# A change to a kernel

A Trainium2 kernel in Tile for eight cores. Each change is traced through the code before it is run; then its result is given, and at the end why.

## The inputs

From the reference program:

~~~python
D_MODEL = 1024
BATCH = 1
SEQ = 256
DEPTH = 1
GRID_W = 64
CTX_LEN = 256
EPS = 1e-6
GLA_HEADS = 4
GLA_DK = 64
GLA_DV = 128
GLA_RANK = 16
GLA_TAU = 16.0
GLA_CHUNK = 64
GLA_QK_W = GLA_HEADS * GLA_DK
GLA_V_W = GLA_HEADS * GLA_DV
MLA_HEADS = 8
MLA_Q_RANK = 256
MLA_KV_RANK = 128
MLA_NOPE = 64
MLA_ROPE = 32
MLA_V = 64
MLA_QK = MLA_NOPE + MLA_ROPE
MLA_SCALE = MLA_QK ** -0.5
ROPE_BASE = 10000.0
Q_BLOCK = 128
N_EXPERTS = 32
TOP_K = 4
D_FF = 1024
SWIGLU_LIMIT = 7.0
SWIGLU_ALPHA = 1.702
IN_SPLITS = (GLA_QK_W, GLA_QK_W, GLA_V_W, GLA_V_W, GLA_RANK, GLA_RANK,
             MLA_Q_RANK, MLA_KV_RANK, MLA_ROPE, D_MODEL, D_MODEL)
D_IN = sum(IN_SPLITS)
kernel_name = "hybrid_gla_mla_moe_diffusion_block"
~~~

The reference program's inputs, by name, type and shape, before any split over the cores:

~~~text
x: bfloat16 [1, 256, 1024]
c: bfloat16 [1, 1024]
ctx: bfloat16 [1, 256, 1024]
c_ctx: bfloat16 [1024]
w_mod: bfloat16 [1, 1024, 6144]
b_mod: bfloat16 [1, 6144]
g_pre_mix: bfloat16 [1, 1024]
g_post_mix: bfloat16 [1, 1024]
g_pre_ffn: bfloat16 [1, 1024]
g_post_ffn: bfloat16 [1, 1024]
w_in: bfloat16 [1, 1024, 4032]
gla_w_a2_f: bfloat16 [1, 16, 256]
gla_b_a_f: bfloat16 [1, 256]
gla_w_a2_b: bfloat16 [1, 16, 256]
gla_b_a_b: bfloat16 [1, 256]
gla_g_norm: bfloat16 [1, 128]
mla_g_q: bfloat16 [1, 256]
mla_w_uq: bfloat16 [1, 256, 768]
mla_g_kv: bfloat16 [1, 128]
mla_w_uk: bfloat16 [1, 128, 512]
mla_w_uv: bfloat16 [1, 128, 512]
w_br_gla: bfloat16 [1, 512, 1024]
w_br_mla: bfloat16 [1, 512, 1024]
w_out: bfloat16 [1, 1024, 1024]
router_w: bfloat16 [1, 1024, 32]
router_b: bfloat16 [1, 32]
w_gate: bfloat16 [1, 32, 1024, 1024]
b_gate: bfloat16 [1, 32, 1024]
w_up: bfloat16 [1, 32, 1024, 1024]
b_up: bfloat16 [1, 32, 1024]
w_down: bfloat16 [1, 32, 1024, 1024]
b_down: bfloat16 [1, 32, 1024]
~~~

## The kernel

This version passes the check below. Parts that the changes do not touch are left out, as marked.

~~~python
import numpy as np
import ml_dtypes
import concourse.bass as bass
from concourse import mybir
DBG = False
DBGN = []
F32 = mybir.dt.float32
BF = mybir.dt.bfloat16
ACTF = mybir.ActivationFunctionType
OP = mybir.AluOpType
AX = mybir.AxisListType
G = [list(range(8))]
ALL = ("core_a", "core_b", "hbm")
EPS = 1e-6
GR = (9, 4, 4, 1)
WB = 25
WARM = 10
WARM2 = 3
INFL = 3
C = 128
def input_shard_spec():
    return {
# ... lines 23 to 43 left out
CN = ["ident", "Tf", "Tb", "Uf", "Ub", "Vf", "Vb", "ones", "iota", "one", "sel"]
# ... lines 45 to 69 left out
def _same():
    i = np.arange(128)
    return ((i[:, None] % 32) == (i[None, :] % 32)).astype(np.float32)
def _bsel():
    m = np.zeros((32, 4, 2, 128), np.float32)
    for j in range(4):
        for hf in range(2):
            for q in range(4):
                m[j * 8 + 2 * q + hf, j, hf, q * 32 : q * 32 + 32] = 1.0
    m = m.reshape(32, 1024)
    return np.concatenate([m, m]).astype(ml_dtypes.bfloat16)
# ... lines 81 to 94 left out
def _pairmask():
    m = np.zeros((8, 8), np.float32)
    for r in range(8):
        m[r, 2 * (r // 2)] = 1.0
        m[r, 2 * (r // 2) + 1] = 1.0
    return m
def kernel(tc, ins, outs):
    nc = tc.nc
    V, S, T, P = nc.vector, nc.scalar, nc.tensor, nc.gpsimd
# ... lines 104 to 109 left out
    def dbg(name, ap):
        if DBG:
            d = nc.dram_tensor("dbg_" + name, list(ap.shape), ap.dtype)
            DBGN.append("dbg_" + name)
            nc.scalar.dma_start(out=d[:] if hasattr(d, "__getitem__") else d, in_=ap)
    from contextlib import ExitStack
    st = ExitStack()
    order = ExitStack()
    ORD = mybir.EngineType
    with st:
# ... lines 120 to 123 left out
        def psum(shape, dt=F32):
            return ps.tile(shape, dt, tag="b", name="psb")
        cc2 = pp.tile([128, 2], BF, name="cc2")
        S.preload_act_table_set("natural_log_exp_and_others")
        cst = pp.tile([128, len(CN) * 128], BF, name="cst")
        K = {n: cst[:, i * 128 : (i + 1) * 128] for i, n in enumerate(CN)}
        def after(a, b):
            tc.add_manual_dep(
                a.ins, b.ins.name,
                mybir.DependencyInfo(mybir.DependencyClass.NoSync, mybir.DependencyReason.DATA),
                reason="order on the engine",
            )
        def gate_on(d, trig, why="leaves the DMA queues to the exchange"):
            tc.add_manual_dep(
                d.ins, trig.ins.name,
                mybir.DependencyInfo(mybir.DependencyClass.Sync, mybir.DependencyReason.DATA),
                reason=why,
            )
        wt = {}
        stream = []
        def gu_stream(e):
            for h in range(4):
                stream.append(("w_gate", e, h))
                stream.append(("w_up", e, h))
        def d_stream(e):
            for h in range(4):
                stream.append(("w_down", e, h))
        gu_stream(0)
        for e in range(3):
# ... lines 153 to 156 left out
        def feed(n, trig=None):
            for i_ in range(n):
                if not stream:
                    return
                k, e, h = stream.pop(0)
                w = wp.tile([128, 8, 256], BF, tag="w", name="w")
                src = ins[k][0, e].rearrange("(k p) f -> p k f", p=128)
                last = not stream
                d = nc.sync.dma_start(out=w[:, 0 : 5 if last else 8, :], in_=src[:, 0 : 5 if last else 8, h * 256 : h * 256 + 256])
                if trig is not None and i_ == 0:
                    gate_on(d, trig)
                if len(issued) >= INFL:
                    gate_on(d, issued[-INFL], "bounded number of weight loads in flight")
                issued.append(d)
                if last:
                    nc.sync.dma_start(out=w[:, 5:8, :], in_=src[:, 5:8, h * 256 : h * 256 + 256])
                wt[(k, e, h)] = w
        vec = pp.tile([128, 96], F32, name="vec")
        mod2 = pp.tile([128, 32], F32, name="mod2")
        bc = pp.tile([128, 4, 256], F32, name="bc")
        bgu = pp.tile([128, 64], F32, name="bgu")
        bdn = pp.tile([4, 1024], BF, name="bdn")
        same = pp.tile([128, 128], F32, name="same")
        X = pp.tile([128, 2, 1024], BF, name="X")
        x1 = pp.tile([128, 256], F32, name="x1")
        cw = pp.tile([128, 2, 4], F32, name="cw")
        ones1 = pp.tile([1, 128], BF, name="ones1")
        V.memset(ones1[:], 1.0)
        acts = [pp.tile([128, 8, C], BF, name="act%d" % i) for i in range(2)]
        zrow = pp.tile([1, 512], BF, name="zrow")
        epsc = pp.tile([128, 1], F32, name="epsc")
        V.memset(epsc[:], EPS)
        lnsc = pp.tile([128, 1], F32, name="lnsc")
# ... lines 190 to 194 left out
        xin = ap_.tile([128, 4, 1024], BF, name="xin")
        hxT = mp.tile([128, 8, 512], BF, name="hxT")
        oK2, oQ, oK, oV, oG, oL, oZ = 0, 64, 128, 192, 256, 320, 448
        W = mp.tile([128, 8, 704], BF, name="W")
        wm = ap_.tile([128, 2048], BF, name="wm")
        wm2 = mp.tile([128, 4096], BF, name="wm2")
        vst = ap_.tile([128, 128], BF, name="vst")
        vst2 = pp.tile([64, 128], BF, name="vst2")
        wbr = pp.tile([128, 8, 128], BF, name="wbr")
        wout = pp.tile([128, 1024], BF, name="wout")
        rw = pp.tile([128, 8, 32], BF, name="rw")
        rb = pp.tile([1, 32], BF, name="rb")
        xown = pp.tile([128, 256], BF, name="xown")
# ... lines 208 to 215 left out
        VO = {}
# ... lines 217 to 220 left out
        warm = ap_.tile([128, 512], BF, name="warm")
# ... lines 222 to 225 left out
        ec = mp.tile([128, 2], F32, name="ec")
# ... lines 227 to 229 left out
        scl = mp.tile([128, 2], BF, name="scl")
        V.tensor_tensor(scl[:], cc2[:], ec[:], OP.mult)
        pmod = psum([128, 32])
        for j in range(16):
            T.matmul(pmod[:, 2 * j : 2 * j + 2], wm[:, j * 128 : j * 128 + 128], scl[:], start=True, stop=True)
        m1 = mp.tile([128, 32], F32, name="m1")
        m1_done = V.tensor_copy(m1[:], pmod[:])
        m1a = mp.tile([128, 8, 32], F32, name="m1a")
        def gather(dst, src, pat="R p f -> S p R f", srcs=None, form="repeat", dsts=None):
            dsts = dsts or [dst]
            with tc.collective(replica_groups=G, shared_outs=dsts, sems=1) as cc:
                (r,) = cc.sems
                inc = 0
                for (d_, s_, *p_) in srcs or [(dst, src)]:
                    pt_ = p_[0] if p_ else pat
                    inc += cc.remote_dma_broadcast_einops(d_, s_, remote_sem=r, sizes={"b": 2} if "(b p)" in pt_ else None, **{form: pt_})
                cc.wait_inc(r, inc, acquire=dsts)
            return cc.last_trigger
# ... lines 248 to 250 left out
        def wld(o, n, src):
            d = nc.sync.dma_start(out=W[:, :, o : o + n], in_=win[:, :, src])
            if o == oL:
                gate_on(d, m1_done)
        P.memset(W[:, :, oL + 48 : oL + 64], 0.0)
        wld(oL, 16, bass.ds(pid * 16 + 1568, 16))
        wld(oL + 16, 16, bass.ds(pid * 16 + 1824, 16))
        wld(oL + 32, 16, bass.ds(pid * 16 + 1696, 16))
        wld(oL + 64, 32, slice(1536, 1568))
        wld(oL + 96, 32, slice(1952, 1984))
        wld(oK, 64, bass.ds(h_ * 64 + 256, 64))
        wld(oV, 64, bass.ds(pid * 64 + 512, 64))
        wld(oQ, 64, bass.ds(h_ * 64, 64))
        wld(oG, 64, bass.ds(pid * 64 + 1024, 64))
        P.tensor_copy(W[:, :, oK2 : oK2 + 64], W[:, :, oK : oK + 64])
        wa2 = mp.tile([128, 128], BF, name="wa2")
        V.memset(wa2[64:128, :], 0.0)
        after(nc.gpsimd.dma_start(out=wa2[64:80, 0:64], in_=ins["gla_w_a2_f"][0]), trig1)
        after(nc.gpsimd.dma_start(out=wa2[80:96, 64:128], in_=ins["gla_w_a2_b"][0]), trig1)
        after(nc.gpsimd.dma_start(out=wa2[96:97, 0:64], in_=ins["gla_b_a_f"][:]), trig1)
        after(nc.gpsimd.dma_start(out=wa2[96:97, 64:128], in_=ins["gla_b_a_b"][:]), trig1)
        wuq = mp.tile([128, 2, 96], BF, name="wuq")
        after(nc.gpsimd.dma_start(out=wuq[:], in_=ins["mla_w_uq"][0].rearrange("(k p) c -> p k c", p=128)), trig1)
        wuk = mp.tile([128, 64], BF, name="wuk")
        after(nc.gpsimd.dma_start(out=wuk[:], in_=ins["mla_w_uk"][0]), trig1)
        wuv = mp.tile([128, 64], BF, name="wuv")
        after(nc.gpsimd.dma_start(out=wuv[:], in_=ins["mla_w_uv"][0]), trig1)
        nc.sync.dma_start(out=cst[:, 128:], in_=cst_d[:, 128:])
        rope = mp.tile([128, 2, 256], F32, name="rope")
        nc.sync.dma_start(out=rope[64:96].rearrange("p a b -> p (a b)"), in_=rope_d[:])
        gn = mp.tile([128, 64], BF, name="gn")
        after(nc.gpsimd.dma_start(out=gn[:], in_=ins["gla_g_norm"][0:1, :].to_broadcast([128, 64])), trig1)
        pm = mp.tile([128, 8], F32, name="pm")
        nc.sync.dma_start(out=pm[:], in_=pm_d[bass.ds(pid, 1), :].to_broadcast([128, 8]))
        wld(oZ, 128, bass.ds(pid * 128 + 1984, 128))
        wld(oZ + 128, 128, bass.ds(pid * 128 + 3008, 128))
        nc.sync.dma_start(out=wm2[:, 0:2048], in_=ins["w_mod"][0][:, 2048:4096])
        bsel = pp.tile([64, 4, 2, 128], BF, name="bsel")
        late = [
            (wm2[:, 2048:4096], ins["w_mod"][0][:, 4096:6144]),
            (wbr[0:64, :, :], ins["w_br_gla"][0].rearrange("(k p) c -> p k c", p=64)),
            (wbr[64:128, :, :], ins["w_br_mla"][0].rearrange("(k p) c -> p k c", p=64)),
            (wout[:], ins["w_out"][0]),
            (bsel[:].rearrange("p a b c -> p (a b c)"), bsel_d[:]),
            (vst2[0:32, :], ins["b_gate"][0].rearrange("e (f p) -> (e f) p", p=128)),
            (vst2[32:64, :], ins["b_up"][0].rearrange("e (f p) -> (e f) p", p=128)),
            (same[:], same_d[:]),
        ]
        for q in range(4):
            for b in range(2):
                late.append((
                    xown[q * 32 + b * 16 : q * 32 + b * 16 + 16, :],
                    ins["x"][0][bass.ds(pid * 16 + b * 128, 16), q * 256 : q * 256 + 256],
                ))
        late.append((rw[:], ins["router_w"][0].rearrange("(k p) c -> p k c", p=128)))
        late.append((rb[:], ins["router_b"][:]))
        late.append((bdn[:], ins["b_down"][0]))
        def late_loads(n, trig=None):
            for _ in range(min(n, len(late))):
                o_, i_ = late.pop(0)
                d_ = nc.sync.dma_start(out=o_, in_=i_)
                if trig is not None:
                    gate_on(d_, trig)
                    trig = None
        pv = psum([128, 128], BF)
        T.transpose(pv[:], vst[:], K["ident"])
        vec_c = V.tensor_copy(vec[:], pv[:, 0:96])
        pw_ = psum([128, 512])
        for i in range(4):
            T.matmul(pw_[:], warm[:, 0:128], warm[:], start=i == 0, stop=i == 3)
        modc = mp.tile([128, 32], F32, name="modc")
        V.tensor_reduce(modc[:], m1a[:].rearrange("p r f -> p f r"), AX.X, OP.add)
        bm = vec[:, 0:16].unsqueeze(2).to_broadcast([128, 16, 2])
        V.tensor_tensor(modc[:].rearrange("p (j x) -> p j x", x=2), modc[:].rearrange("p (j x) -> p j x", x=2), bm, OP.add)
        avec = mp.tile([128, 8, 2], F32, name="avec")
        gpm = vec[:, VO["g_pre_mix"] : VO["g_pre_mix"] + 8]
        V.scalar_tensor_tensor(avec[:], modc[:, 16:32].rearrange("p (j x) -> p j x", x=2), 1.0, gpm.unsqueeze(2).to_broadcast([128, 8, 2]), OP.add, OP.mult)
        dbg("modc", modc[:])
        ss = mp.tile([128, 4], F32, name="ss")
        junk = ap_.tile([128, 1024], BF, name="junk")
        junk2 = ap_.tile([128, 1024], BF, name="junk2")
        for b in range(4):
            if b % 2 == 0:
                S.activation(junk[:], xin[:, b, :], ACTF.Square, accum_out=ss[:, b : b + 1])
            else:
                sq_ = V.scalar_tensor_tensor(junk2[:], xin[:, b, :], 1.0, xin[:, b, :], OP.mult, OP.mult, accum_out=ss[:, b : b + 1])
        after(vec_c, sq_)
        rstd = mp.tile([128, 4], F32, name="rstd")
        def rsq(out, in_, n):
            S.activation(out, in_, ACTF.Ln, scale=1.0 / n, bias=epsc[0 : out.shape[0], :])
            S.activation(out, out, ACTF.Exp, scale=-0.5)
        dg = ap_.tile([128, 4, 128], BF, name="dg")
        for i in range(2):
            rsq(rstd[:, 2 * i : 2 * i + 2], ss[:, 2 * i : 2 * i + 2], 1024.0)
            for b in (2 * i, 2 * i + 1):
                V.tensor_scalar(dg[:, b, :], K["ident"], rstd[:, b : b + 1], None, OP.mult)
        for kt in range(8):
            pt = psum([128, 512])
            for b in range(4):
                T.matmul(pt[:, b * 128 : b * 128 + 128], xin[:, b, kt * 128 : kt * 128 + 128], dg[:, b, :], start=True, stop=True)
            V.tensor_scalar(hxT[:, kt, 0:256], pt[:, 0:256], avec[:, kt, 0:1], modc[:, 2 * kt : 2 * kt + 1], OP.mult, OP.add)
            S.activation(hxT[:, kt, 256:512], pt[:, 256:512], ACTF.Identity, scale=avec[:, kt, 1:2], bias=modc[:, 2 * kt + 1 : 2 * kt + 2])
        dbg("hxT", hxT[:])
        plat = psum([128, 512])
        pzt = [psum([128, 192]) for _ in range(4)]
        for kt in range(8):
            T.matmul(plat[:], W[:, kt, oL : oL + 128], hxT[:, kt, :], start=kt == 0, stop=kt == 7)
            for b in (2, 3, 0, 1):
                n = 192 if b < 2 else 128
                T.matmul(pzt[b][:, 0:n], hxT[:, kt, b * 128 : b * 128 + 128], W[:, kt, oK : oK + n], start=kt == 0, stop=kt == 7)
        ax.close()
        gx = ExitStack()
        gp_ = gx.enter_context(tc.sbuf_pool(name="mid", bufs=1, reuse_waits="tile"))
        order.enter_context(tc.manual_schedule(engines={ORD.SP, ORD.PE, ORD.DVE, ORD.Activation}))
        zaT = gp_.tile([128, 512], BF, name="zaT")
        P.memset(zaT[96:128, :], 1.0)
        lsrc = mp.tile([48, 512], BF, name="lsrc")
        ls_done = V.tensor_copy(lsrc[:], plat[0:48, :])
        S.activation(zaT[64:96, :], plat[64:96, :], ACTF.Copy)
        krT = gp_.tile([128, 512], BF, name="krT")
        S.activation(krT[64:96, :], plat[96:128, :], ACTF.Copy)
        latT = gp_.tile([128, 2, 256], BF, name="latT")
        ckvT = gp_.tile([128, 512], BF, name="ckvT")
        gp = "R p f -> S (R p) f"
        tl = gather(None, None, dsts=[latT[:], ckvT[:]], srcs=[
            (ckvT[:], lsrc[16:32, :], gp),
            (latT[:, 0, :], lsrc[0:16, 0:256], gp),
            (latT[:, 1, :], lsrc[32:48, 0:256], gp)])
        late_loads(4, ls_done)
        feed(3)
        for _ in range(GR[0] - 3):
            late_loads(3)
            feed(1)
        late_loads(99)
        pl = psum([128, 512])
        for b in range(4):
            T.matmul(pl[:, b * 128 : b * 128 + 128], zaT[64:128, b * 128 : b * 128 + 128], wa2[64:128, :], start=True, stop=True)
        la = gp_.tile([128, 4, 128], BF, name="la")
        lt = gp_.tile([128, 512], F32, name="lt")
        S.activation(lt[:], pl[:], ACTF.Abs)
        S.activation(lt[:], lt[:], ACTF.Exp, scale=-1.0)
        S.activation(lt[:], lt[:], ACTF.Ln, bias=1.0)
        zt = gp_.tile([128, 4, 128], BF, name="zt")
        gate = gp_.tile([128, 2, 64], F32, name="gate")
        zgs = gp_.tile([128, 2, 64], F32, name="zgs")
        for b in range(4):
            V.tensor_copy(zt[:, b, :], pzt[b][:, 0:128])
        for b in range(2):
            V.tensor_copy(zgs[:, b, :], pzt[b][:, 128:192])
        qT = gp_.tile([128, 256], BF, name="qT")
        kT = gp_.tile([128, 256], BF, name="kT")
        pqk = []
        for o in (oQ, oK2):
            pz = psum([128, 256])
            for kt in range(8):
                T.matmul(pz[:], W[:, kt, o : o + 128], hxT[:, kt, 0:256], start=kt == 0, stop=kt == 7)
            pqk.append(pz)
        V.scalar_tensor_tensor(la[:].rearrange("p b c -> p (b c)"), pl[:], 0.0, lt[:], OP.min, OP.subtract)
        S.activation(qT[0:64, :], pqk[0][0:64, :], ACTF.Copy, scale=0.125)
        S.activation(kT[0:64, :], pqk[1][0:64, :], ACTF.Copy, scale=16.0)
        V.tensor_scalar(kT[64:128, :], pqk[0][64:128, :], 16.0, None, OP.mult)
        V.tensor_scalar(qT[64:128, :], pqk[1][64:128, :], 0.125, None, OP.mult)
        dbg("zt", zt[:])
        dbg("qT", qT[:])
        dbg("la", la[:])
        pc = psum([128, 256])
        for b in range(2):
            for d, tn in ((0, "Tf"), (1, "Tb")):
                T.matmul(pc[d * 64 : d * 64 + 64, b * 128 : b * 128 + 128], la[:, b, d * 64 : d * 64 + 64], K[tn], start=True, stop=True)
        pr = psum([128, 512])
        def rmm(ob, d, srcs):
            for i, (mn, sb) in enumerate(srcs):
                T.matmul(pr[:, ob * 128 + d * 64 : ob * 128 + d * 64 + 64], K[mn], la[:, sb, d * 64 : d * 64 + 64], start=i == 0, stop=i == len(srcs) - 1)
        for b in range(2):
            rmm(b, 0, [("Uf", b)])
            rmm(b, 1, [("Ub", b)])
        rmm(2, 0, [("Vf", 2), ("ones", 3)])
        rmm(2, 1, [("Vb", 2)])
        rmm(3, 0, [("Vf", 3)])
        rmm(3, 1, [("Vb", 3), ("ones", 2)])
        er = gp_.tile([128, 4, 2, 64], F32, name="er")
        S.activation(er[:].rearrange("p a b c -> p (a b c)"), pr[:], ACTF.Exp)
        ecum = gp_.tile([128, 256], F32, name="ecum")
        einv = gp_.tile([128, 256], F32, name="einv")
        S.activation(ecum[:], pc[:], ACTF.Exp)
        S.activation(einv[:], pc[:], ACTF.Exp, scale=-1.0)
        kend = gp_.tile([128, 4, 2, 64], BF, name="kend")
        V.tensor_tensor(kend[:], er[:], zt[:, :, 0:64].unsqueeze(2).to_broadcast([128, 4, 2, 64]), OP.mult)
        prot = psum([128, 256])
        T.matmul(prot[64:96, :], K["sel"][64:96, 64:96], krT[64:96, 0:256], start=True, stop=True, tile_position=(64, 64))
        t1r = gp_.tile([128, 256], F32, name="t1r")
        t2r = gp_.tile([128, 256], F32, name="t2r")
        t3r = gp_.tile([128, 256], F32, name="t3r")
        t4r = gp_.tile([128, 256], F32, name="t4r")
        qdec = gp_.tile([128, 256], BF, name="qdec")
        kinv = gp_.tile([128, 256], BF, name="kinv")
        V.tensor_tensor(qdec[:], qT[:], ecum[:], OP.mult)
        V.tensor_tensor(kinv[:], kT[:], einv[:], OP.mult)
        V.tensor_tensor(t2r[64:96, :], prot[64:96, :], rope[64:96, 1, :], OP.mult)
        wuqg = gp_.tile([128, 2, 96], BF, name="wuqg")
        wuqr = gp_.tile([128, 2, 2, 2, 8], BF, name="wuqr")
        for hh in range(2):
            o = VO["mla_g_q"] + hh
            P.tensor_scalar(wuqg[:, hh, :], wuq[:, hh, :], vec[:, o : o + 1], None, OP.mult)
        for e in range(2):
            P.tensor_copy(wuqr[:, :, :, e, :], wuqg[:, :, 64:96].rearrange("p k (h e f) -> p k h e f", h=2, e=2)[:, :, :, 1 - e, :])
        o = VO["mla_g_kv"]
        wkv = gp_.tile([128, 2, 64], BF, name="wkv")
        P.tensor_scalar(wkv[:, 0, :], wuk[:], vec[:, o : o + 1], None, OP.mult)
        P.tensor_scalar(wkv[:, 1, :], wuv[:], vec[:, o : o + 1], None, OP.mult)
        psx = psum([128, 64])
        for b in (2, 3):
            T.matmul(psx[:], kend[:, b].rearrange("p d c -> p (d c)"), zt[:, b, 64:128], start=b == 2, stop=b == 3)
        pds = [psum([128, 2, 64]), psum([128, 2, 64])]
        for b in range(2):
            for o in range(2):
                T.matmul(pds[o][:, b, :], kend[o * 64 : o * 64 + 64, b].rearrange("p d c -> p (d c)"), zt[o * 64 : o * 64 + 64, b, 64:128], start=True, stop=True)
        sqkv = gp_.tile([128, 512], BF, name="sqkv")
        V.tensor_tensor(sqkv[:], ckvT[:], ckvT[:], OP.mult)
        sqq = gp_.tile([128, 2, 256], BF, name="sqq")
        V.tensor_tensor(sqq[:], latT[:], latT[:], OP.mult)
        pk = psum([64, 512])
        T.matmul(pk[:], wkv[:, 0, :], ckvT[:], start=True, stop=True)
        pq = psum([128, 256])
        pqr = psum([128, 256])
        for hh in range(2):
            T.matmul(pq[0:96, :], wuqg[:, hh, :], latT[:, hh, :], start=hh == 0, stop=hh == 1)
        for hh in range(2):
            T.matmul(pqr[64:96, :], wuqr[:, hh].rearrange("p a b c -> p (a b c)"), latT[:, hh, :], start=hh == 0, stop=hh == 1, tile_position=(0, 64))
        pstk = psum([128, 512])
        T.matmul(pstk[:], K["one"], sqkv[:], start=True, stop=True)
        pstq = psum([128, 260])
        for hh in range(2):
            T.matmul(pstq[:, 0:256], K["one"], sqq[:, hh, :], start=hh == 0, stop=hh == 1)
        for b in range(4):
            T.matmul(pstq[:, 256 + b : 257 + b], sqkv[:, b * 128 : b * 128 + 128], K["one"][:, 0:1], start=True, stop=True)
        rkv = gp_.tile([128, 512], F32, name="rkv")
        rsq(rkv[:], pstk[:], 128.0)
        rq = gp_.tile([96, 256], F32, name="rq")
        S.activation(rq[:], pstq[0:96, 0:256], ACTF.Ln, scale=1.0 / 256.0, bias=epsc[0:96, :])
        S.activation(rq[:], rq[:], ACTF.Exp, scale=-0.5, bias=lnsc[0:96, :])
        rkt = gp_.tile([128, 4], F32, name="rkt")
        rsq(rkt[:], pstq[:, 256:260], 128.0)
        V.tensor_tensor(t3r[64:96, :], pq[64:96, :], rope[64:96, 0, :], OP.mult)
        V.tensor_tensor(t4r[64:96, :], pqr[64:96, :], rope[64:96, 1, :], OP.mult)
        V.tensor_tensor(t3r[64:96, :], t3r[64:96, :], t4r[64:96, :], OP.add)
        zs = gp_.tile([128, 2, 256], F32, name="zs")
        pz = psum([128, 2, 256])
        for i in range(2):
            for kt in range(8):
                T.matmul(pz[:, i, :], W[:, kt, oZ + i * 128 : oZ + i * 128 + 128], hxT[:, kt, 0:256], start=kt == 0, stop=kt == 7)
        zmg = pp.tile([128, 2, 256], F32, name="zmg")
        def softplus(z, t):
            S.activation(t, z, ACTF.Abs)
            S.activation(t, t, ACTF.Exp, scale=-1.0)
            S.activation(t, t, ACTF.Ln, bias=1.0)
        def logsig(z, t):
            return V.scalar_tensor_tensor(t, z, 0.0, t, OP.min, OP.subtract)
        sf = gp_.tile([128, 4, 64], F32, name="sf")
        sb_ = gp_.tile([128, 4, 64], BF, name="sb_")
        V.tensor_copy(sf[0:64, 0, :], psx[0:64, :])
        V.tensor_copy(sf[64:128, 3, :], psx[64:128, :])
        for i in range(3):
            n = i
            V.scalar_tensor_tensor(sf[0:64, n + 1, :], sf[0:64, n, :], ecum[0:64, n * 64 + 63 : n * 64 + 64], pds[n % 2][0:64, n // 2, :], OP.mult, OP.add)
            n = 3 - i
            V.scalar_tensor_tensor(sf[64:128, n - 1, :], sf[64:128, n, :], ecum[64:128, n * 64 : n * 64 + 1], pds[n % 2][64:128, n // 2, :], OP.mult, OP.add)
        S.activation(sb_[:], sf[:], ACTF.Copy)
        dbg("sf", sf[:])
        attF = gp_.tile([128, 2, 128], BF, name="attF")
        attB = gp_.tile([128, 2, 128], BF, name="attB")
        pas = []
        for d in range(2):
            pt = psum([128, 2, 128])
            for b in range(2):
                T.matmul(pt[:, b, :], kinv[d * 64 : d * 64 + 64, b * 128 : b * 128 + 128], qdec[d * 64 : d * 64 + 64, b * 128 : b * 128 + 128], start=True, stop=True)
            pas.append(pt)
        mkT = gp_.tile([96, 512], BF, name="mkT")
        mqT = gp_.tile([96, 256], BF, name="mqT")
        P.tensor_tensor(t1r[64:96, :], krT[64:96, 0:256], rope[64:96, 0, :], OP.mult)
        P.tensor_tensor(mkT[64:96, 0:256], t1r[64:96, :], t2r[64:96, :], OP.add)
        P.tensor_copy(mkT[64:96, 256:512], krT[64:96, 256:512])
        V.tensor_tensor(mkT[0:64, :], pk[:], rkv[0:64, :], OP.mult)
        V.tensor_tensor(mqT[64:96, :], t3r[64:96, :], rq[64:96, :], OP.mult)
        V.tensor_tensor(mqT[0:64, :], pq[0:64, :], rq[0:64, :], OP.mult)
        for d, dst, mn in ((0, attF, "Tf"), (1, attB, "Tb")):
            V.tensor_tensor(dst[:], pas[d][:], K[mn].unsqueeze(1).to_broadcast([128, 2, 128]), OP.mult)
        comb_o = pp.tile([128, 2, 128], BF, name="comb_o")
        pT = gp_.tile([128, 4, 256], BF, name="pT")
        rs = gp_.tile([128, 2], F32, name="rs")
        mxv = gp_.tile([128, 2], F32, name="mxv")
        psc = []
        for b in range(2):
            pscore = psum([128, 512])
            T.matmul(pscore[:], mqT[:, b * 128 : b * 128 + 128], mkT[:], start=True, stop=True)
            psc.append(pscore)
        pmod2 = psum([128, 32])
        for j in range(32):
            T.matmul(pmod2[:, j : j + 1], wm2[:, j * 128 : j * 128 + 128], scl[:, 0:1], start=True, stop=True)
        m2 = gp_.tile([128, 34], F32, name="m2")
        S.activation(m2[:, 0:32], pmod2[:], ACTF.Copy)
        po = psum([128, 2, 64])
        for b in range(2):
            T.matmul(po[:, b, :], attF[:, b, :], zt[:, b, 64:128], start=True, stop=False)
            T.matmul(po[:, b, :], attB[:, b, :], zt[:, b, 64:128], start=False, stop=False)
            for o in range(2):
                n = 2 * b + o
                T.matmul(po[o * 64 : o * 64 + 64, b, :], qdec[:, n * 64 : n * 64 + 64], sb_[:, n, :], start=False, stop=True)
        gss = m2[:, 32:34]
        junkg = gp_.tile([128, 64], BF, name="junkg")
        for b in range(2):
            S.activation(junkg[:], po[:, b, :], ACTF.Square, accum_out=gss[:, b : b + 1])
        m2a = pp.tile([128, 8, 34], F32, name="m2a")
        gather(m2a[:], m2[:])
        gssa = m2a[:, :, 32:34]
        pes = []
        for b in range(2):
            V.tensor_reduce(mxv[:, b : b + 1], psc[b][:], AX.X, OP.max, negate=True)
        for b in range(2):
            pe = gp_.tile([128, 512], BF, name="pe%d" % b)
            S.activation(pe[:], psc[b][:], ACTF.Exp, bias=mxv[:, b : b + 1], accum_out=rs[:, b : b + 1])
            pes.append(pe)
        pv2 = psum([128, 4, 64])
        for b in range(4):
            T.matmul(pv2[:, b, :], ckvT[:, b * 128 : b * 128 + 128], wkv[:, 1, :], start=True, stop=True)
        og = gp_.tile([128, 2, 64], F32, name="og")
        S.activation(og[:], po[:], ACTF.Copy)
        gt = gp_.tile([128, 2, 64], F32, name="gt")
        softplus(zgs[:], gt[:])
        logsig(zgs[:], gt[:])
        zgg = gp_.tile([128, 2, 64], F32, name="zgg")
        P.tensor_tensor(zgg[:], zgs[:], gn[:].unsqueeze(1).to_broadcast([128, 2, 64]), OP.mult)
        softplus(pz[:], zs[:])
        dbg("og", og[:])
        dbg("mqT", mqT[:])
        dbg("mkT", mkT[:])
        mv = gp_.tile([128, 4, 64], BF, name="mv")
        V.tensor_tensor(mv[:], pv2[:], rkt[:].unsqueeze(2).to_broadcast([128, 4, 64]), OP.mult)
        gs = gp_.tile([128, 2, 8], F32, name="gs")
        V.tensor_tensor(gs[:], gssa.rearrange("p r b -> p b r"), pm[:].unsqueeze(1).to_broadcast([128, 2, 8]), OP.mult)
        gr = gp_.tile([128, 2], F32, name="gr")
        V.tensor_reduce(gr[:], gs[:], AX.X, OP.add)
        rsq(gr[:], gr[:], 128.0)
        S.activation(gate[:], gt[:], ACTF.Exp)
        pts = []
        for b in range(2):
            ptt = psum([128, 4, 128], BF)
            for kb in range(4):
                T.transpose(ptt[:, kb, :], pes[b][:, kb * 128 : kb * 128 + 128], K["ident"])
            pts.append(ptt)
        V.tensor_copy(pT[:, :, 0:128], pts[0][:])
        V.tensor_copy(pT[:, :, 128:256], pts[1][:])
        V.reciprocal(rs[:], rs[:])
        V.tensor_tensor(gate[:], gate[:], zgg[:], OP.mult)
        pom = psum([128, 2, 64])
        for b in range(2):
            for kb in range(4):
                T.matmul(pom[:, b, :], pT[:, kb, b * 128 : b * 128 + 128], mv[:, kb, :], start=kb == 0, stop=kb == 3)
        for b in range(2):
            V.scalar_tensor_tensor(comb_o[:, b, 0:64], og[:, b, :], gr[:, b : b + 1], gate[:, b, :], OP.mult, OP.mult)
        for b in range(2):
            V.tensor_scalar(comb_o[:, b, 64:128], pom[:, b, :], rs[:, b : b + 1], None, OP.mult)
        dbg("comb_o", comb_o[:])
        osrc = pp.tile([128, 256], BF, name="osrc")
        pt = psum([128, 256], BF)
        for b in range(2):
            T.transpose(pt[:, b * 128 : b * 128 + 128], comb_o[:, b, :], K["ident"])
        V.tensor_copy(osrc[:], pt[:])
        oall = pp.tile([128, 8, 256], BF, name="oall")
        gather(oall[:], osrc[:])
        pw_ = psum([128, 512])
        for i in range(WARM2):
            T.matmul(pw_[:], K["ident"], cst[:, 0:512], start=i == 0, stop=i == WARM2 - 1)
        V.tensor_reduce(mod2[:], m2a[:, :, 0:32].rearrange("p r f -> p f r"), AX.X, OP.add)
        after_o = V.tensor_tensor(mod2[:], mod2[:], vec[:, 16:48], OP.add)
        feed(GR[1], after_o)
        V.tensor_tensor(mod2[:, 0:8], mod2[:, 0:8], vec[:, VO["g_post_mix"] : VO["g_post_mix"] + 8], OP.mult)
        V.scalar_tensor_tensor(mod2[:, 16:24], mod2[:, 16:24], 1.0, vec[:, VO["g_pre_ffn"] : VO["g_pre_ffn"] + 8], OP.add, OP.mult)
        V.tensor_tensor(mod2[:, 24:32], mod2[:, 24:32], vec[:, VO["g_post_ffn"] : VO["g_post_ffn"] + 8], OP.mult)
        mhl = pp.tile([128, 2, 32], BF, name="mhl")
        V.tensor_copy(mhl[:, 0, :], mod2[:])
        V.tensor_tensor(mhl[:, 1, :], mod2[:], mhl[:, 0, :], OP.subtract)
        logsig(pz[:], zs[:])
        S.activation(zmg[:], zs[:], ACTF.Exp)
        gx.close()
        mx.close()
        ox = ExitStack()
        op_ = ox.enter_context(tc.sbuf_pool(name="outp", bufs=1, reuse_waits="tile"))
        prow = psum([64, 128], BF)
        T.transpose(prow[:], mhl[:].rearrange("p a b -> p (a b)"), K["ident"])
        mrow = pp.tile([64, 128], BF, name="mrow")
        V.tensor_copy(mrow[:], prow[:])
        pv3 = psum([128, 64], BF)
        T.transpose(pv3[:], vst2[:], K["ident"][0:64, 0:64])
        pA = psum([128, 256])
        pB = psum([128, 256])
        for R in range(8):
            T.matmul(pA[:], wbr[0:64, R, :], oall[0:64, R, :], start=R == 0, stop=R == 7)
        for R in range(8):
            T.matmul(pB[:], wbr[64:128, R, :], oall[64:128, R, :], start=R == 0, stop=R == 7)
        mA = op_.tile([128, 256], F32, name="mA")
        mB = op_.tile([128, 256], F32, name="mB")
        mT = op_.tile([128, 256], BF, name="mT")
# ... lines 654 to 658 left out
        ysrc = op_.tile([128, 2, 1024], BF, name="ysrc")
        for b in range(2):
            for hf in range(2):
                py = psum([128, 512])
                T.matmul(py[:], mT[:, b * 128 : b * 128 + 128], wout[:, hf * 512 : hf * 512 + 512], start=True, stop=True)
                if hf:
                    S.activation(ysrc[:, b, 512:1024], py[:], ACTF.Copy)
                else:
                    V.tensor_copy(ysrc[:, b, 0:512], py[:])
# ... lines 668 to 670 left out
        yall = op_.tile([128, 2, 1024], BF, name="yall")
        def scatter(dst, src):
            return gather(dst, src, pat="R (S p) b d -> S (R p) b d", form="rearrange")
        scatter(yall[:], ysrc[:])
        feed(GR[2], after_y)
        for jj in range(2):
            pb = psum([128, 2, 256])
            for j2 in range(2):
                for hf in range(2):
                    T.matmul(pb[:, j2, hf * 128 : hf * 128 + 128], bsel[:, jj * 2 + j2, hf, :], mrow[:], start=True, stop=True)
            V.tensor_copy(bc[:, jj * 2 : jj * 2 + 2, :], pb[:])
        a4 = op_.tile([128, 4], F32, name="a4")
        j4 = op_.tile([128, 256], F32, name="j4")
        S.activation(j4[:], xown[:], ACTF.Square, accum_out=a4[:, 3:4])
        def tok_sum(src):
            o = psum([128, 256])
            for q in range(4):
                for b in range(2):
                    T.matmul(o[q * 32 : q * 32 + 32, :], K["sel"][:, b * 32 : b * 32 + 32], src[:, b, q * 256 : q * 256 + 256], start=b == 0, stop=b == 1, tile_position=(0, q * 32))
            return o
        yo = tok_sum(yall)
        t1 = op_.tile([128, 256], F32, name="t1")
        V.tensor_tensor(t1[:], yo[:], bc[:, 0, :], OP.mult)
        jy = op_.tile([128, 256], F32, name="jy")
        jt = op_.tile([128, 256], F32, name="jt")
        S.activation(jy[:], yo[:], ACTF.Square, accum_out=a4[:, 0:1])
        S.activation(j4[:], t1[:], ACTF.Square, accum_out=a4[:, 1:2])
        V.scalar_tensor_tensor(jt[:], t1[:], 2.0, xown[:], OP.mult, OP.mult, accum_out=a4[:, 2:3])
        p4 = psum([128, 4])
        T.matmul(p4[:], same[:], a4[:], start=True, stop=True)
        r1 = op_.tile([128, 1], F32, name="r1")
        rsq(r1[:], p4[:, 0:1], 1024.0)
        s4 = op_.tile([128, 4], F32, name="s4")
        V.tensor_copy(s4[:], p4[:])
        sx = op_.tile([128, 1], F32, name="sx")
# ... lines 706 to 710 left out
        t2 = op_.tile([128, 256], F32, name="t2")
        V.tensor_tensor(t2[:], x1[:], bc[:, 2, :], OP.mult)
        r2 = op_.tile([128, 1], F32, name="r2")
        rsq(r2[:], sx[:], 1024.0)
        h2 = op_.tile([128, 256], BF, name="h2")
# ... lines 716 to 719 left out
        h2T = op_.tile([128, 2, 128], BF, name="h2T")
        pt = psum([128, 2, 128], BF)
        for hf in range(2):
            T.transpose(pt[:, hf, :], h2[:, hf * 128 : hf * 128 + 128], K["ident"])
        after_x = V.tensor_copy(h2T[:], pt[:])
        feed(GR[3], after_x)
        plg = psum([32, 32])
        T.matmul(plg[:], ones1[:, 0:32], rb[:], start=True, stop=False)
        for kt in range(8):
            q, hf = kt // 2, kt % 2
# ... lines 730 to 734 left out
        mx8 = op_.tile([32, 8], F32, name="mx8")
        V.max(mx8[:], lg[:])
        nm1 = op_.tile([32, 1], F32, name="nm1")
        V.tensor_scalar(nm1[:], mx8[:, 0:1], -1.0, None, OP.mult)
        eg = op_.tile([32, 32], F32, name="eg")
        last_exp = S.activation(eg[:], lg[:], ACTF.Exp, bias=nm1[:])
        em = op_.tile([32, 32], F32, name="em")
        es = op_.tile([32, 1], F32, name="es")
        V.scalar_tensor_tensor(em[:], lg[:], mx8[:, 3:4], eg[:], OP.is_ge, OP.mult, accum_out=es[:])
        V.reciprocal(es[:], es[:])
        cw_s = op_.tile([32, 32], F32, name="cw_s")
# ... lines 746 to 757 left out
        mask = ep.tile([128, 2, 4], BF, name="mask")
# ... lines 759 to 762 left out
        ppos = psum([128, 2, 4])
        T.matmul(ppos[:, 0, :], K["Vb"], mask[:, 0, :], start=True, stop=True)
        T.matmul(ppos[:, 1, :], K["ones"], mask[:, 0, :], start=True, stop=False)
        T.matmul(ppos[:, 1, :], K["Vb"], mask[:, 1, :], start=False, stop=True)
        cnt = ep.tile([1, 4], mybir.dt.int32, name="cnt")
        V.tensor_scalar(cnt[:], pcnt[:], float(C), 1.0, OP.min, OP.max)
        why = "clamped just above"
        cmx = ep.tile([1, 1], mybir.dt.int32, name="cmx")
        cmf = ep.tile([1, 1], F32, name="cmf")
        V.tensor_reduce(cmf[:], pcnt[:], AX.X, OP.max)
        V.tensor_copy(cmx[:], cmf[:])
        pos = ep.tile([128, 2, 4], F32, name="pos")
        mneg = ep.tile([128, 2, 4], F32, name="mneg")
        V.tensor_scalar(mneg[:], mask[:], -1024.0, 1024.0, OP.mult, OP.add)
        V.scalar_tensor_tensor(pos[:], ppos[:], 16.0, mneg[:], OP.mult, OP.add)
        sl = ep.tile([128, 2, 4, C], BF, name="sl")
        slw = ep.tile([128, 2, 4, C], BF, name="slw")
        def onehot(e):
            for b in range(2):
                o_ = V.tensor_scalar(sl[:, b, e, :], K["iota"], pos[:, b, e : e + 1], None, OP.is_equal)
            return o_
        oh1 = [onehot(e) for e in range(2)][0]
        shp = []
        for en in (nc.tensor, nc.vector, nc.scalar):
# ... lines 787 to 792 left out
            if en is not nc.tensor:
                mv_ = en.move_shape(regs[4:], [[(1, v), (C, 2)] for v in vals])
            shp.append((regs, mv_))
        (tsh, tmv), (vsh, vmv), (ash, amv) = shp
        Xg = ep.tile([128, 4, 8, C], BF, name="Xg")
        ovl, (over,) = nc.values_load_multi_w_load_instructions(cmx[:], engines=[ORD.PE, ORD.DVE, ORD.Activation, ORD.Pool, ORD.SP], min_val=0, max_val=256, skip_runtime_bounds_check_because="a count of 256 tokens")
        ovi = {i_.ins.engine: i_ for i_ in ovl}
        def gather_tok(e):
            for hf in range(2):
# ... lines 802 to 809 left out
                if hf:
                    for k2 in range(2):
                        i_ = S.activation(Xg[:, e, 4 + 2 * k2 : 6 + 2 * k2, :].shape_from_register(ash[4 + e]), pg[:, 2 * k2 : 2 * k2 + 2, :].shape_from_register(ash[4 + e]), ACTF.Copy)
                        after(i_, amv)
                        if e == 2:
# ... lines 815 to 828 left out
        cwb = ep.tile([128, 2, 4], BF, name="cwb")
        V.tensor_copy(cwb[:], cw[:])
        cwT = ep.tile([4, 256], BF, name="cwT")
        pt = psum([4, 256], BF)
        for b in range(2):
            T.transpose(pt[:, b * 128 : b * 128 + 128], cwb[:, b, :], K["ident"])
        V.tensor_copy(cwT[:], pt[:])
        ab = ep.tile([128, 2, 4, 256], BF, name="ab")
        mall = [ep.tile([128, 2, 256], BF, name="mall%d" % q) for q in range(4)]
        accp = [psum([128, 2, 256]) for q in range(4)]
        def acc_init():
          for q in range(4):
            T.matmul(accp[q][:].rearrange("p b d -> p (b d)"), zrow[:, 0:128], zrow[:], start=True, stop=False)
            for b in range(2):
                T.matmul(accp[q][:, b, :], cwT[:, b * 128 : b * 128 + 128], bdn[:, q * 256 : q * 256 + 256], start=False, stop=False)
        swT = ep.tile([128, 4, 256], BF, name="swT")
        def scat_mat(e):
            pt = psum([128, 256], BF)
            for b in range(2):
                T.transpose(pt[:, b * 128 : b * 128 + 128], slw[:, b, e, :], K["ident"])
            V.tensor_copy(swT[:, e, :], pt[:])
        gus = []
        for q in range(2):
            t_ = (ep.tile([128, 2, 2, C], BF, name="gu%d" % q), ep.tile([128, 2, C], BF, name="sg%d" % q), ep.tile([128, 2, C], F32, name="uf%d" % q))
            P.memset(t_[1][:], 0.0)
            P.memset(t_[0][:], 0.0)
            gus.append(t_)
        def send_q(cc, q):
            return cc.remote_dma_broadcast_einops(mall[q][:], ab[:, :, q, :], remote_sem=cc.sems[q], rearrange="R (S p) b d -> S (R p) b d")
        inc5_ = []
        def down(e, act, cc5):
            Y = ep.tile([128, 1024], BF, name="Y%d" % (e % 2))
            def scat(q):
                yq = Y[:, q * 256 : q * 256 + 256]
                for b in range(2):
                    T.matmul(accp[q][:, b, :], swT[:, e, b * 128 : b * 128 + 128], yq, start=False, stop=e == 3 and b == 1)
                if e == 3:
                    S.activation(ab[:, :, q, :], accp[q][:], ACTF.Copy)
                    inc5_.append(send_q(cc5, q))
            for q in range(4):
                pd = psum([128, 256])
# ... lines 870 to 873 left out
                if (q % 2 and e < 3) or q == 3:
                    S.activation(yq, pd[:], ACTF.Copy)
                else:
                    V.tensor_copy(yq, pd[:])
# ... lines 878 to 909 left out
        fw = [ep.tile([128, 8, 256], BF, name="fw%d" % i) for i in range(2)]
        posr = ep.tile([128, 2, 4], F32, name="posr")
        slr = ep.tile([128, 2, 2, C], BF, name="slr")
        Xr = ep.tile([128, 8, C], BF, name="Xr")
        swr = ep.tile([128, 256], BF, name="swr")
        actr = ep.tile([128, 8, C], BF, name="actr")
        def rest():
            V.tensor_scalar(posr[:], pos[:], float(C), None, OP.subtract)
            with tc.For_i(0, 4) as e:
                def load(i, k, h):
                    src = ins[k][0].rearrange("e (k p) f -> p (e k) f", p=128)
                    P.dma_start(out=fw[i][:], in_=src[:, bass.ds(e * 8, 8), bass.ds(h * 256, 256)])
# ... lines 922 to 924 left out
                for hf in range(2):
# ... lines 926 to 930 left out
                    V.tensor_copy(Xr[:, hf * 4 : hf * 4 + 4, :], pg[:])
                pt = psum([128, 256], BF)
                for b in range(2):
                    T.transpose(pt[:, b * 128 : b * 128 + 128], slr[:, 1, b, :], K["ident"])
                V.tensor_copy(swr[:], pt[:])
                gu, sg, _ = gus[0]
                with tc.For_i(0, 4) as h:
# ... lines 938 to 983 left out
        t3 = ep.tile([128, 256], F32, name="t3")
        j3 = ep.tile([128, 256], F32, name="j3")
        a3 = ep.tile([128, 1], F32, name="a3")
        S.activation(j3[:], mo[:], ACTF.Square, accum_out=a3[:])
        V.tensor_tensor(t3[:], mo[:], bc[:, 3, :], OP.mult)
        p3 = psum([128, 1])
        T.matmul(p3[:], same[:], a3[:], start=True, stop=True)
        r3 = ep.tile([128, 1], F32, name="r3")
        rsq(r3[:], p3[:], 1024.0)
        fin = ep.tile([128, 256], BF, name="fin")
        V.scalar_tensor_tensor(fin[:], t3[:], r3[:], x1[:], OP.mult, OP.add)
        fo = [ep.tile([128, 2, 256], BF, name="fo%d" % q) for q in range(4)]
# ... lines 996 to 1004 left out
~~~

## The check

Each version is built for the chip and then run in the instruction-level simulator with its race detector on. The run must end, and the outputs must be finite and agree with the reference within bounds. A version can fail by a data race, a semaphore race, a deadlock, NaN or inf, wrong values, a read of memory that it has not written, or a refusal by the build. The simulator fills memory that was never written with NaN and refuses most reads of bytes that still belong to an earlier tile. Tile gives a tile its slot at its first write; tiles of one tag take their slots in the order in which the code first writes them, while other ready work may be reordered; a deadlock over slots is found when the kernel is built.

## Change 1, to the kernel above

~~~diff
--- before.py
+++ after.py
@@ -365,8 +365,8 @@
         zaT = gp_.tile([128, 512], BF, name="zaT")
         P.memset(zaT[96:128, :], 1.0)
         lsrc = mp.tile([48, 512], BF, name="lsrc")
-        ls_done = V.tensor_copy(lsrc[:], plat[0:48, :])
-        S.activation(zaT[64:96, :], plat[64:96, :], ACTF.Copy)
+        za_done = S.activation(zaT[64:96, :], plat[64:96, :], ACTF.Copy)
+        V.tensor_copy(lsrc[:], plat[0:48, :])
         krT = gp_.tile([128, 512], BF, name="krT")
         S.activation(krT[64:96, :], plat[96:128, :], ACTF.Copy)
         latT = gp_.tile([128, 2, 256], BF, name="latT")
@@ -376,7 +376,7 @@
             (ckvT[:], lsrc[16:32, :], gp),
             (latT[:, 0, :], lsrc[0:16, 0:256], gp),
             (latT[:, 1, :], lsrc[32:48, 0:256], gp)])
-        late_loads(4, ls_done)
+        late_loads(4, za_done)
         feed(3)
         for _ in range(GR[0] - 3):
             late_loads(3)
@@ -458,17 +458,18 @@
         wkv = gp_.tile([128, 2, 64], BF, name="wkv")
         P.tensor_scalar(wkv[:, 0, :], wuk[:], vec[:, o : o + 1], None, OP.mult)
         P.tensor_scalar(wkv[:, 1, :], wuv[:], vec[:, o : o + 1], None, OP.mult)
-        psx = psum([128, 64])
+        pstt = psum([128, 5, 64])
+        psx = pstt[:, 0, :]
         for b in (2, 3):
-            T.matmul(psx[:], kend[:, b].rearrange("p d c -> p (d c)"), zt[:, b, 64:128], start=b == 2, stop=b == 3)
-        pds = [psum([128, 2, 64]), psum([128, 2, 64])]
+            T.matmul(psx, kend[:, b].rearrange("p d c -> p (d c)"), zt[:, b, 64:128], start=b == 2, stop=b == 3)
+        pds = [pstt[:, 1:3, :], pstt[:, 3:5, :]]
         for b in range(2):
             for o in range(2):
                 T.matmul(pds[o][:, b, :], kend[o * 64 : o * 64 + 64, b].rearrange("p d c -> p (d c)"), zt[o * 64 : o * 64 + 64, b, 64:128], start=True, stop=True)
         sqkv = gp_.tile([128, 512], BF, name="sqkv")
-        V.tensor_tensor(sqkv[:], ckvT[:], ckvT[:], OP.mult)
+        S.activation(sqkv[:], ckvT[:], ACTF.Square)
         sqq = gp_.tile([128, 2, 256], BF, name="sqq")
-        V.tensor_tensor(sqq[:], latT[:], latT[:], OP.mult)
+        S.activation(sqq[:], latT[:], ACTF.Square)
         pk = psum([64, 512])
         T.matmul(pk[:], wkv[:, 0, :], ckvT[:], start=True, stop=True)
         pq = psum([128, 256])
@@ -494,6 +495,12 @@
         V.tensor_tensor(t3r[64:96, :], pq[64:96, :], rope[64:96, 0, :], OP.mult)
         V.tensor_tensor(t4r[64:96, :], pqr[64:96, :], rope[64:96, 1, :], OP.mult)
         V.tensor_tensor(t3r[64:96, :], t3r[64:96, :], t4r[64:96, :], OP.add)
+        pas = []
+        for d in range(2):
+            pt = psum([128, 2, 128])
+            for b in range(2):
+                T.matmul(pt[:, b, :], kinv[d * 64 : d * 64 + 64, b * 128 : b * 128 + 128], qdec[d * 64 : d * 64 + 64, b * 128 : b * 128 + 128], start=True, stop=True)
+            pas.append(pt)
         zs = gp_.tile([128, 2, 256], F32, name="zs")
         pz = psum([128, 2, 256])
         for i in range(2):
@@ -519,19 +526,13 @@
         dbg("sf", sf[:])
         attF = gp_.tile([128, 2, 128], BF, name="attF")
         attB = gp_.tile([128, 2, 128], BF, name="attB")
-        pas = []
-        for d in range(2):
-            pt = psum([128, 2, 128])
-            for b in range(2):
-                T.matmul(pt[:, b, :], kinv[d * 64 : d * 64 + 64, b * 128 : b * 128 + 128], qdec[d * 64 : d * 64 + 64, b * 128 : b * 128 + 128], start=True, stop=True)
-            pas.append(pt)
         mkT = gp_.tile([96, 512], BF, name="mkT")
         mqT = gp_.tile([96, 256], BF, name="mqT")
         P.tensor_tensor(t1r[64:96, :], krT[64:96, 0:256], rope[64:96, 0, :], OP.mult)
         P.tensor_tensor(mkT[64:96, 0:256], t1r[64:96, :], t2r[64:96, :], OP.add)
         P.tensor_copy(mkT[64:96, 256:512], krT[64:96, 256:512])
         V.tensor_tensor(mkT[0:64, :], pk[:], rkv[0:64, :], OP.mult)
-        V.tensor_tensor(mqT[64:96, :], t3r[64:96, :], rq[64:96, :], OP.mult)
+        P.tensor_tensor(mqT[64:96, :], t3r[64:96, :], rq[64:96, :], OP.mult)
         V.tensor_tensor(mqT[0:64, :], pq[0:64, :], rq[0:64, :], OP.mult)
         for d, dst, mn in ((0, attF, "Tf"), (1, attB, "Tb")):
             V.tensor_tensor(dst[:], pas[d][:], K[mn].unsqueeze(1).to_broadcast([128, 2, 128]), OP.mult)
~~~

### Trace

1. The diff, hunk by hunk.
 - Hunk 1: the copies of `plat` swap. ScalarE fills `zaT[64:96]` first and is named `za_done`; VectorE then fills `lsrc`.
 - Hunk 2: the gate of `late_loads(4, ...)` moves from `ls_done` to `za_done`.
 - Hunk 3: `psx`, `pds[0]` and `pds[1]`, three tiles of tag "b", become slices of one tile `pstt` of [128, 5, 64]. `sqkv` and `sqq` move from VectorE to ScalarE `Square`.
 - Hunks 4 and 5: the block of `pas` matmuls moves from after the `sf` loop to before `pz`. `mqT[64:96]` moves from VectorE to GpSimd.

2. Hunk 1. Does any reader lose its writer? `zaT[64:96]` and `lsrc[0:48]` keep the same sources and destinations, and `krT[64:96]` still follows. Both engines read the bank of `plat`, and Tile orders two engines on one bank of a tensor, so the reads come one after another. `P.memset(zaT[96:128, :], 1.0)` touches other partitions. `lsrc` is complete before the exchange through the dependency on its write. No byte changes hands.

3. Hunk 2. Can the gate form a cycle? The SP queue now waits for the first ScalarE copy, which needs only the `plat` accumulation and the memory of `zaT`. The late loads bring `wm2[:, 2048:4096]`, `wbr`, `wout` and similar; `za_done` needs none of them. The name `ls_done` is used nowhere else in the printed lines. The gate only shifts when the loads start.

4. Hunk 3, size and indices. `pstt` holds 5 × 64 = 320 fp32 per partition, 1280 bytes, inside one 2 KiB bank. `psx` is columns 0–63, `pds[0]` is columns 64–191, `pds[1]` is columns 192–319. `pds[o][:, b, :]` gives columns 64–127 and 128–191 for o=0, and 192–255 and 256–319 for o=1. The columns are disjoint, and the later `psx[0:64, :]` and `pds[n % 2][0:64, n // 2, :]` index these slices with the right rank.

5. Hunk 3, accumulation bits. Does a `start=True` of `pds` spoil `psx`? The `psx` group issues b=2 with start and b=3 without, and ends there. Each `pds` matmul is a complete group with `start=True, stop=True`. The first of them clears the bank's bits but not its data, and nothing accumulates in `pstt` afterwards. The sum in columns 0–63 survives, so the bits give no wrong value.

6. Hunk 3, concurrency in the array. What rows of the array do the `pds` matmuls use? The operands are `kend[o * 64 : o * 64 + 64, b]` and `zt[o * 64 : o * 64 + 64, b, 64:128]`. For o=0 they start at partition 0 and cover rows 0–63. For o=1 they start at partition 64 and cover rows 64–127. The stationary operand has 2 × 64 = 128 columns, so every one of the four outputs covers all 128 PSUM partitions, all four quadrants.
 The issue order is (b=0,o=0) to columns 64–127, (b=0,o=1) to columns 192–255, (b=1,o=0) to columns 128–191, (b=1,o=1) to columns 256–319. Consecutive matmuls therefore lie on disjoint row groups. The Trainium skill's page on TensorE says that matmuls on distinct row groups run concurrently, with starts about 4 ns apart; their completion order does not keep their writes apart in time.

7. Do those concurrent writes meet in one bank? Before the change `pds = [psum([128, 2, 64]), psum([128, 2, 64])]` gave each value of o its own tile, and each live tile has its own bank. Now both row tiles write `pstt`, one bank, in the same quadrants. The Trainium skill's page on PSUM says that TensorE writes from different row tiles of one tiling mode into one bank × quadrant raise `PSUM_COLLISION`, that this holds at four or more fp32 columns, and that software must keep them apart. Each output here has 64 columns. Disjoint columns do not help, because the collision is by bank × quadrant.

8. Does anything order the pair? Both are on TensorE. Tile gives two instructions of TensorE queue order only, with no semaphore between them, and queue order is not enough across row tiles. No other engine's result stands between the two matmuls: all four need only `kend` and `zt`, ready before `psx` ran. `psx` itself uses all 128 rows, so it shares row groups with either neighbour and separates nothing within the four. The pairs (b=0,o=0) and (b=0,o=1) stay unordered, as do the next two pairs.

9. Does the moved `pas` block have the same fault? Its row tile is `kinv[d * 64 : d * 64 + 64, ...]`, but each d has its own `psum([128, 2, 128])`, hence its own bank. `qdec` and `kinv` are written by VectorE well above the new place. Within one d both matmuls use the same row tile. This block is clean.

10. Does the earlier `pas` block deadlock over slots? The bank count of the pool is in lines left out; PSUM has eight banks. When `pas` is first written, `pstt`, `pk`, `pq`, `pqr`, `pstk` and `pstq` are live: six, and `pas` makes eight. `pz` then needs one freed: `pqr` is freed by `t4r`, and `pstk` and `pstq` by the ScalarE `Ln` reads, all of which stand earlier in the order. Those three serve `pz` and the two `pscore` tiles; the `sf` loop, which waits on none of these, frees `pstt`. No cycle appears.

11. The `Square` moves. `sqkv` and `sqq` read `ckvT` and `latT`, gathered and acquired by `cc.wait_inc`. ScalarE has issued the exponentials for `er`, `ecum` and `einv` before, and `rsq(rkv...)` needs the squares after, so its order holds. `Square` is a function this kernel already evaluates on ScalarE, and the outputs are SBUF tiles. VectorE loses two instructions, whose results reach the matmuls through the tracked writes.

12. The GpSimd move. `t3r`, `rq` and `mqT` are all in SBUF, so no PSUM operand reaches GpSimd. `t3r` is finished by VectorE and `rq` by ScalarE; these are tracked dependencies. The VectorE write of `mqT[0:64]` covers other partitions, and the `pscore` matmul depends on both. Nothing is left uncovered.

13. Weighing. The reorderings and engine moves close. The merge into `pstt` is the fault: it keeps every column disjoint and every sum intact, yet puts row tiles 0–63 and 64–127 into one bank with only queue order between them. This follows from the fixed issue order, so it does not depend on an unusual schedule, and it comes before any value could be compared. The forecast is a PSUM bank conflict between the o=0 and o=1 matmuls, reported as a data race.

Verdict before the run: it fails with a data race (chance of passing: 6 in 100).

### Result

The version failed with a data race.

~~~text
concourse.bass_interp.WorkerRaceCondition: Worker process crashed during simulation: 1 (exit code 1), 2 (exit code 1), 3 (exit code 1), 4 (exit code 1), 5 (exit code 1), 6 (exit code 1), 7 (exit code 1), 8 (exit code 1)
Worker 1 raised bass_rust.PsumBankConflict: PSUM bank conflict (core 0): PE WRITE(psb_513) and the earlier PE WRITE(psb_513) both use PSUM bank 5, partitions 0-31, and nothing orders them: the earlier instruction is PE instruction #278 and engine PE is only synchronized with PE instructions through #270. PSUM collision: two Tensor Engine matmuls from different row tiles (stationary operands at SBUF partitions 0 and 64, tiling mode 64x128) write the same PSUM bank quadrant (partitions 0-127 and 0-127) without ordering. The PE array runs different row tiles of one tiling mode concurrently; on tr [cut]
Prior Instruction I-516 :  PE Matmult out=[dt.float32@psb_513_set+64:[[320, 128], [1, 64]]] in=[dt.bfloat16@zt_435_set+64:[[512, 64], [1, 64]], dt.bfloat16@kend_491_set:[[512, 64], [1, 128]]] start_tensor_calc=True stop_tensor_calc=True tile_size=(64, 128) tile_position=(0, 0) ldweights=False  layer=timed_kernel
Current Instruction I-517 :  PE Matmult out=[dt.float32@psb_513_set+192:[[320, 128], [1, 64]]] in=[dt.bfloat16@zt_435_set+32832:[[512, 64], [1, 64]], dt.bfloat16@kend_491_set+32768:[[512, 64], [1, 128]]] start_tensor_calc=True stop_tensor_calc=True tile_size=(64, 128) tile_position=(64, 0) ldweights=False  layer=timed_kernel
Prior Instruction Traceback:
File "kernel.py", line 468, in kernel
T.matmul(pds[o][:, b, :], kend[o * 64 : o * 64 + 64, b].rearrange("p d c -> p (d c)"), zt[o * 64 : o * 64 + 64, b, 64:128], start=True, stop=True)
~~~

## Trying a fix

Steps 6 to 8 found this: I-516 and I-517 are (b=0,o=0) and (b=0,o=1), writing psb_513 at +64 and +192 in bank 5 from partitions 0 and 64. The message is cut after "on tr". Each row tile needs its own bank; `psx` may stay beside `pds[0]`.

~~~diff
--- before.py
+++ after.py
@@ -459,9 +459,9 @@
         P.tensor_scalar(wkv[:, 0, :], wuk[:], vec[:, o : o + 1], None, OP.mult)
         P.tensor_scalar(wkv[:, 1, :], wuv[:], vec[:, o : o + 1], None, OP.mult)
-        pstt = psum([128, 5, 64])
+        pstt = psum([128, 3, 64])
         psx = pstt[:, 0, :]
         for b in (2, 3):
             T.matmul(psx, kend[:, b].rearrange("p d c -> p (d c)"), zt[:, b, 64:128], start=b == 2, stop=b == 3)
-        pds = [pstt[:, 1:3, :], pstt[:, 3:5, :]]
+        pds = [pstt[:, 1:3, :], psum([128, 2, 64])]
         for b in range(2):
             for o in range(2):
~~~

The o=0 outputs stay in `pstt` and the o=1 outputs get another live tile, so no bank receives both row tiles. `psx` ends before `pds[0]` starts and uses the full array. The new risk is slots: seven are live before `pas`, but `pqr`, `pstk` and `pstq` are released by earlier reads, so `pas` and `pz` find room if the pool likely has eight. A hidden fault in the moved work is the smaller risk. Chance of passing: 86 in 100.

The patched version passed the check.

The run confirms that the patched version builds, finds slots and passes with the moved `pas` block and engine changes in place; it was not run on a chip, and no hunk was tested alone. The patch cures the fault. It gives up part of the merge: three state tiles become two, not one. The pool's bank count is in left-out lines, so the forecast's "likely has eight" was a guess that the pass does not settle.

## Why change 1 failed

The deciding rule is on the Trainium skill's PSUM page and in the message: different row tiles of one tiling mode must not write one bank × quadrant at once, and queue order on TensorE does not prevent it. Before the change, two `psum([128, 2, 64])` tiles protected the same loop.

A chip would be harmed: the page measured error 1004 at four or more fp32 columns per matmul, and these write 64.

The trace in hindsight. The forecast was right, by the true cause. Steps 6 to 8 decided it, and they hold.

The count in step 10, "six, and `pas` makes eight", holds: `pstt`, `pk`, `pq`, `pqr`, `pstk` and `pstq` are six. Only the pool's bank count is unseen, so its "No cycle appears" rested on left-out lines.

The failing run settles that its build found no slot deadlock, since the simulation reached the matmuls. The patched version, with one tile more, was also built, and it ran to its end, which also bears out steps 9, 11 and 12 as far as the check goes.

To carry over. When separate PSUM tiles are merged into one bank, work out the row tile of each matmul from the start partition and height of its operands: two row tiles of one tiling mode writing the same quadrants of one bank need more than TensorE queue order, even at disjoint columns.
